# A change to a kernel

A Trainium2 kernel in Tile for eight cores. Each change is traced through the code before it is run; then its result is given, and at the end why.

## The inputs

From the reference program:

~~~python
D_MODEL = 1024
BATCH = 1
SEQ = 2048
DEPTH = 1
POOL_WINDOWS = (2, 4, 8, 16)
POOL_GROUPS = len(POOL_WINDOWS)
POOL_GROUP_DIM = D_MODEL // 8
POOL_WIDTH = POOL_GROUPS * POOL_GROUP_DIM
HGRN_HEAD_DIM = 128
HGRN_HEADS = D_MODEL // HGRN_HEAD_DIM
HGRN_WIDTH = HGRN_HEADS * HGRN_HEAD_DIM
CHUNK = 64
NORM_EPS = 1e-6
IN_SIZES = (POOL_WIDTH, POOL_WIDTH, HGRN_WIDTH, HGRN_WIDTH, HGRN_WIDTH, HGRN_WIDTH, D_MODEL, D_MODEL)
IN_WIDTH = sum(IN_SIZES)
kernel_name = "hybrid_pool_hgrn2_gated_block"
_drawn_inputs = setup_float32
def setup_float32(seed: int = 0) -> dict:
    key = jax.random.key(0)
    ks = jax.random.split(key, 16)
    L, D = DEPTH, D_MODEL
    nrm = jax.random.normal
    return {
        "x": nrm(ks[0], (BATCH, SEQ, D), jnp.float32),
        "c": nrm(ks[1], (BATCH, D), jnp.float32),
        "w_ada": nrm(ks[2], (L, D, 3 * D), jnp.float32) * (0.5 * D ** -0.5),
        "b_ada": nrm(ks[3], (L, 3 * D), jnp.float32) * 0.02,
        "g_pre": 1.0 + 0.02 * nrm(ks[4], (L, D), jnp.float32),
        "g_post": 1.0 + 0.02 * nrm(ks[5], (L, D), jnp.float32),
        "w_in": nrm(ks[6], (L, D, IN_WIDTH), jnp.float32) * D ** -0.5,
        "pool_w": nrm(ks[7], (L, POOL_GROUPS, POOL_GROUP_DIM, POOL_GROUP_DIM), jnp.float32) * POOL_GROUP_DIM ** -0.5,
        "pool_scale": 1.0 + 0.02 * nrm(ks[8], (L, POOL_WIDTH), jnp.float32),
        "lb_logits": nrm(ks[9], (L, HGRN_WIDTH), jnp.float32),
        "hgrn_norm_g": 1.0 + 0.02 * nrm(ks[10], (L, HGRN_HEAD_DIM), jnp.float32),
        "w_pool_o": nrm(ks[11], (L, POOL_WIDTH, D), jnp.float32) * POOL_WIDTH ** -0.5,
        "w_hgrn_o": nrm(ks[12], (L, HGRN_WIDTH, D), jnp.float32) * HGRN_WIDTH ** -0.5,
        "w_out": nrm(ks[13], (L, D, D), jnp.float32) * D ** -0.5,
    }
def setup_float32(seed=0):
    import zlib
    import numpy as np
    out = dict(_drawn_inputs(seed))
    spreads = {}
    factors = {'g_pre': 6.838, 'g_post': 22.411, 'pool_scale': 26.62, 'hgrn_norm_g': 64.0}
    for name, (base, spread) in spreads.items():
        noise = np.random.default_rng([zlib.crc32(name.encode()), seed]).standard_normal(out[name].shape)
        drawn = base * np.exp(spread * noise) if base else spread * noise
        out[name] = __import__('jax').numpy.asarray(drawn.astype(out[name].dtype))
    for name, factor in factors.items():
        out[name] = (out[name] * factor).astype(out[name].dtype)
    return out
def setup_inputs():
    return {k: jnp.asarray(v).astype(jnp.bfloat16) for k, v in setup_float32(0).items()}
~~~

## The kernel

This version passes the check below.

~~~python
import ml_dtypes
import numpy as np
import concourse.bass as bass
from concourse import mybir
from concourse.libnrt import PhysicalAddress, get_dma_mask_from_physical, logical_to_physical_core_id
BF = mybir.dt.bfloat16
F32 = mybir.dt.float32
U8 = mybir.dt.uint8
ACT = mybir.ActivationFunctionType
OP = mybir.AluOpType
NCORE = 8
D = 1024
KT = 8
P = 128
HALF = 1024
HALO = 16
EPS = 1e-6
WINDOWS = (2, 4, 8, 16)
MASKED = (1, 2, 4, 8)
def input_shard_spec():
    m = ("core_a", "core_b", "hbm")
    return {"w_ada": (None, None, m)}
def _level_masks():
    out = np.zeros((P, len(MASKED), 8, 64), np.uint8)
    s = np.arange(P)[:, None]
    r = np.arange(64)[None, :]
    for i, b in enumerate(MASKED):
        t = (r // b) * 2 * b + b + r % b
        m = (s // (2 * b) == t // (2 * b)) & (s % (2 * b) < b)
        out[:, i, :, :] = m[:, None, :]
    return out.reshape(P, -1)
def _core_table():
    tab = np.zeros((NCORE, 4 * HALO + 2), np.float32)
    for r in range(NCORE):
        pos = r * P + np.arange(HALO) + 1.0
        for g, w in enumerate(WINDOWS):
            tab[r, g * HALO : (g + 1) * HALO] = 1.0 / np.minimum(pos, w)
        tab[r, 64] = 0.0 if r == 0 else 1.0
        tab[r, 65] = 1.0
    return tab
def kernel(tc, ins, outs):
    nc = tc.nc
    V, S, G, T = nc.vector, nc.scalar, nc.gpsimd, nc.tensor
    out = outs[0]
    ident_d = nc.inline_tensor(np.eye(P, dtype=np.float32).astype(ml_dtypes.bfloat16), name="ident_bf")
    mask_d = nc.inline_tensor(_level_masks(), name="lvl_masks")
    tab_d = nc.inline_tensor(_core_table(), name="core_tab")
    pid = nc.sync.partition_id()
    import contextlib
    with contextlib.ExitStack() as es:
        cst = es.enter_context(tc.sbuf_pool(name="cst", bufs=1))
        wp = es.enter_context(tc.sbuf_pool(name="wp", bufs=1))
        hp = es.enter_context(tc.sbuf_pool(name="hp", bufs=1))
        wk = es.enter_context(tc.sbuf_pool(name="wk", bufs=2))
        pmm = es.enter_context(tc.psum_pool(name="pmm", bufs=3))
        ptr = es.enter_context(tc.psum_pool(name="ptr", bufs=2))
        psc = es.enter_context(tc.psum_pool(name="psc", bufs=2))
        po = es.enter_context(tc.psum_pool(name="po", bufs=1))
        hand = {mybir.EngineType.PE, mybir.EngineType.SP, mybir.EngineType.Activation}
        start = contextlib.ExitStack()
        start.enter_context(tc.manual_schedule(engines=hand | {mybir.EngineType.Pool, mybir.EngineType.DVE}))
        x = ins["x"]
        w_in = ins["w_in"]
        xo = cst.tile([P, 2, D], BF, name="xo")
        xh = cst.tile([2 * HALO, D], BF, name="xh")
        crow = cst.tile([8, P], BF, name="crow")
        brow = cst.tile([3, P], BF, name="brow")
        rows = cst.tile([32, P], BF, name="rows")
        ident = cst.tile([P, P], BF, name="ident")
        masks = cst.tile([P, 4, 512], U8, name="masks")
        tab = cst.tile([P, 66], F32, name="tab")
        mhalf = cst.tile([P, 8], F32, name="mhalf")
        wada = wp.tile([P, KT, 384], BF, name="wada", tag="w8", bufs=6)
        wh = wp.tile([P, KT, 4, P], BF, name="wh")
        wmg = [wp.tile([P, KT, 512], BF, name=f"wmg{i}", tag="w8", bufs=6) for i in range(4)]
        wpv = wp.tile([P, KT, 512], BF, name="wpv", tag="w8", bufs=6)
        wpg = wp.tile([P, KT, 512], BF, name="wpg", tag="w8", bufs=6)
        poolw = wp.tile([P, 4, P], BF, name="poolw")
        wpo = wp.tile([P, 4, D], BF, name="wpo", tag="w8", bufs=6)
        hall = [hp.tile([P, NCORE, KT, P], BF, name=f"hall{h}", tag="h16", bufs=2) for h in range(2)]
        dma = nc.sync.dma_start
        gdma = nc.gpsimd.dma_start
        def after(inst, on):
            tc.add_manual_dep(
                inst.ins,
                on.ins.name,
                mybir.DependencyInfo(mybir.DependencyClass.Sync, mybir.DependencyReason.DATA),
                reason="load order",
            )
            return inst
        def wcols(lo, n):
            return w_in[0, :, lo : lo + n].rearrange("(k p) n -> p k n", p=P)
        def load_wh(j):
            return dma(out=wh[:, :, j, :], in_=w_in[0, :, bass.ds(pid * P + 1024 * (j + 1), P)].rearrange("(k p) n -> p k n", p=P))
        nc.scalar.dma_start(out=ident[:], in_=ident_d[:, :])
        dma(out=crow[:], in_=ins["c"].rearrange("a (k p) -> (a k) p", p=P))
        dma(out=wada[:], in_=ins["w_ada"][0].rearrange("(k p) n -> p k n", p=P))
        dma(out=brow[:], in_=ins["b_ada"][0, bass.ds(pid * 384, 384)].rearrange("(j p) -> j p", p=P))
        dma(out=xo[:, 0, :], in_=x[0, bass.ds(pid * P, P), :])
        dma(out=xo[:, 1, :], in_=x[0, bass.ds(pid * P + HALF, P), :])
        dma(out=xh[0:HALO, :], in_=x[0, bass.ds((pid * P + 2 * HALF - HALO) % (2 * HALF), HALO), :])
        dma(out=xh[HALO:, :], in_=x[0, bass.ds(pid * P + HALF - HALO, HALO), :])
        load_wh(1)
        G.memset(mhalf[:], -0.5)
        gdma(out=rows[0:8, :], in_=ins["g_pre"].rearrange("a (k p) -> (a k) p", p=P))
        gdma(out=rows[8:16, :], in_=ins["g_post"].rearrange("a (k p) -> (a k) p", p=P))
        gdma(out=rows[16:20, :], in_=ins["pool_scale"].rearrange("a (k p) -> (a k) p", p=P))
        gdma(out=rows[20:21, :], in_=ins["hgrn_norm_g"][:, :])
        ada_own = cst.tile([P, 3], F32, name="ada_own")
        adac = cst.tile([P, NCORE, 3], F32, name="adac")
        hts2 = hp.tile([P, 2, KT, P], BF, name="hts2")
        hts = [hts2[:, h] for h in range(2)]
        hpl = hp.tile([P, KT, 2 * P + 2 * HALO], BF, name="hpl")
        hth = hpl[:, :, 2 * P :]
        og = [hp.tile([P, NCORE, P], BF, name=f"og{h}") for h in range(2)]
        ogr = [hp.tile([P, NCORE, P], BF, name=f"ogr{h}") for h in range(2)]
        outb = [hp.tile([P, D], BF, name=f"outb{h}") for h in range(2)]
        ces = contextlib.ExitStack()
        coll = ces.enter_context(
            tc.collective(
                replica_groups=[list(range(NCORE))],
                shared_outs=[adac[:], hall[0][:], hall[1][:], ogr[0][:], ogr[1][:]],
                sems=7,
            )
        )
        sem = coll.sems
        srcs = [xo[:, 0, :], xo[:, 1, :], xh[:]]
        ss = cst.tile([P, 3], F32, name="ss")
        rs = cst.tile([P, 3], F32, name="rs")
        xn = [wk.tile([P, D], BF, name="xn", tag="tmp", bufs=4) for _ in range(2)]
        xn.append(wk.tile([P, D], BF, name="xn", tag="sc"))
        xp = {}
        def square(i):
            n = P if i < 2 else 2 * HALO
            sq = wk.tile([P, D], BF, name="sq", tag="tmp", bufs=4)
            S.activation(sq[0:n, :], srcs[i], ACT.Square, scale=1.0 / 32, accum_out=ss[0:n, i : i + 1])
        def rstd(i):
            V.tensor_scalar_add(rs[:, i : i + 1], ss[:, i : i + 1], EPS)
            G.tensor_tensor(rs[:, i : i + 1], rs[:, i : i + 1], mhalf[:, 0:1], OP.pow)
        def normed(i):
            n = P if i < 2 else 2 * HALO
            V.tensor_scalar(xn[i][0:n, :], srcs[i], rs[0:n, i : i + 1], None, OP.mult)
            for a in range(2):
                xp[i, a] = (ptr if i != 1 else psc).tile([P, 4, n], BF, name="xp", tag="tr" if i != 1 else "sc")
                for k in range(4):
                    kk = 4 * a + k
                    T.transpose(xp[i, a][:, k, :], xn[i][0:n, kk * P : (kk + 1) * P], ident[0:n, 0:n])
        def modulate(i, a, ks=range(4)):
            dst = hts[i] if i < 2 else hth
            for k in ks:
                k = 4 * a + k
                src = xp[i, a][:, k % 4, :]
                if a:
                    S.activation(dst[:, k, :], src, ACT.Identity, bias=adaf[:, k : k + 1], scale=am[:, k : k + 1])
                else:
                    V.tensor_scalar(dst[:, k, :], src, am[:, k : k + 1], adaf[:, k : k + 1], OP.mult, OP.add)
        def spread(h, part, sg_):
            inc = coll.remote_dma_broadcast_einops(hall[h][:, :, part, :], hts[h][:, part, :], remote_sem=sg_, repeat="R p k f -> S p R k f")
            coll.wait_inc(sg_, inc, acquire=[hall[h][:, :, part, :]])
        def spin(n):
            for _ in range(n):
                wt = psc.tile([P, 512], F32, name="wt", tag="sc")
                T.matmul(wt[:, 0:P], ident[:], ident[:], start=True, stop=True)
        def warm(n):
            for _ in range(n):
                wt = psc.tile([P, 512], F32, name="wt", tag="sc")
                T.matmul(wt[:], wada[:, 0, 0:P], wada[:, 0:4, 0:P], start=True, stop=True)
        V.memset(ss[:], 1.0)
        ccp = ptr.tile([P, 8], BF, name="ccp", tag="tr")
        T.transpose(ccp[:], crow[:], ident[0:8, 0:8])
        spin(14)
        ccol = cst.tile([P, 8], F32, name="ccol")
        V.tensor_copy(ccol[:], ccp[:])
        csig = cst.tile([P, 8], F32, name="csig")
        S.activation(csig[:], ccol[:], ACT.Sigmoid)
        cact = cst.tile([P, 8], BF, name="cact")
        V.tensor_mul(cact[:], ccol[:], csig[:])
        adap = po.tile([P, 4], F32, name="adap", tag="o")
        for j in range(3):
            for k in range(KT):
                T.matmul(adap[:, j : j + 1], wada[:, k, j * P : (j + 1) * P], cact[:, k : k + 1], start=k == 0, stop=k == KT - 1)
        bp = ptr.tile([P, 4], BF, name="bp", tag="tr")
        T.transpose(bp[:, 0:3], brow[:], ident[0:3, 0:3])
        colp = pmm.tile([P, 32], BF, name="colp", tag="mm")
        T.transpose(colp[:, 0:21], rows[0:21, :], ident[0:21, 0:21])
        bcol = cst.tile([P, 3], F32, name="bcol")
        V.tensor_copy(bcol[:], bp[:, 0:3])
        square(0)
        square(1)
        ada_done = V.tensor_add(ada_own[:], adap[:, 0:3], bcol[:])
        for i in range(2):
            after(dma(out=wmg[0][:, :, i * 256 : (i + 1) * 256], in_=wcols(5120 + 256 * i, 256)), ada_done)
        inc = coll.remote_dma_broadcast_einops(adac[:], ada_own[:], remote_sem=sem[0], repeat="R p j -> S p R j")
        coll.wait_inc(sem[0], inc, acquire=[adac[:]])
        cols = cst.tile([P, 32], F32, name="cols")
        V.tensor_copy(cols[:, 0:21], colp[:, 0:21])
        warm(5)
        rstd(0)
        normed(0)
        rstd(1)
        normed(1)
        adaf = adac[:].rearrange("p r j -> p (r j)")
        am = cst.tile([P, 8], F32, name="am")
        V.scalar_tensor_tensor(am[:], adaf[:, 8:16], 1.0, cols[:, 0:8], OP.add, OP.mult)
        modulate(0, 0)
        spread(0, slice(0, 4), sem[1])
        modulate(0, 1, range(0, 2))
        spread(0, slice(4, 6), sem[5])
        modulate(0, 1, range(2, 4))
        spread(0, slice(6, 8), sem[6])
        mark = cst.tile([P, 1], BF, name="mark")
        begun = V.tensor_copy(mark[:], hts[0][:, 7, 0:1])
        after(load_wh(0), begun)
        load_wh(2)
        load_wh(3)
        modulate(1, 0)
        modulate(1, 1)
        gates = hp.tile([P, 16, 2, P], BF, name="gates")
        def gate_half(h):
            mg = pmm.tile([P, 4, P], F32, name="mg", tag="mm")
            for i in range(4):
                for k in range(KT):
                    T.matmul(mg[:, i, :], wmg[0][:, k, i * P : (i + 1) * P], hts[h][:, k, :], start=k == 0, stop=k == KT - 1)
            S.activation(gates[:, 0:4, h, :], mg[:], ACT.Sigmoid)
        def gate_group(i, j):
            mg = pmm.tile([P, 2, 2, P], F32, name="mg", tag="mm")
            for m in range(2):
                for k in range(KT):
                    T.matmul(mg[:, m], wmg[i][:, k, (2 * j + m) * P : (2 * j + m + 1) * P], hts2[:, :, k, :], start=k == 0, stop=k == KT - 1)
            lo = 4 * i + 2 * j
            S.activation(gates[:, lo : lo + 2], mg[:], ACT.Sigmoid)
        square(2)
        gate_half(0)
        gate_half(1)
        rstd(2)
        normed(2)
        modulate(2, 0)
        modulate(2, 1)
        dma(out=masks[:], in_=mask_d[:, :].rearrange("p (l n) -> p l n", l=4))
        dma(out=tab[:], in_=tab_d[bass.ds(pid, 1), :].partition_broadcast(P))
        hold = cst.tile([P, 1], BF, name="hold")
        for h in range(2):
            V.tensor_copy(hpl[:, :, h * P : (h + 1) * P], hts[h])
        held = G.tensor_copy(hold[:], hth[:, 0, 0:1])
        spread(1, slice(0, KT), sem[2])
        after(dma(out=wpv[:], in_=wcols(0, 512)), held)
        dma(out=wmg[1][:], in_=wcols(5632, 512))
        dma(out=wpg[:], in_=wcols(512, 512))
        dma(out=poolw[:], in_=ins["pool_w"][0].rearrange("g c d -> c g d"))
        dma(out=wmg[2][:], in_=wcols(6144, 512))
        dma(out=wmg[3][:], in_=wcols(6656, 512))
        dma(out=wpo[:], in_=ins["w_pool_o"][0].rearrange("(k p) n -> p k n", p=P))
        start.close()
        es.enter_context(tc.manual_schedule(engines=hand))
        gpb = cst.tile([P, D], BF, name="gpb")
        def gate_vector():
            gp = cst.tile([P, 8], BF, name="gp")
            V.tensor_mul(gp[:], adaf[:, 16:24], cols[:, 8:16])
            gpr = wk.tile([P, 8, P], BF, name="gpr", tag="tmp", bufs=4)
            V.tensor_copy(gpr[:], gp[:].unsqueeze(2).to_broadcast([P, 8, P]))
            for n in range(2):
                gpp = pmm.tile([P, 512], F32, name="gpp", tag="mm")
                for k in range(4):
                    T.matmul(gpp[:, k * P : (k + 1) * P], gpr[:, 4 * n + k, :], ident[:], start=True, stop=True)
                S.copy(gpb[:, n * 512 : (n + 1) * 512], gpp[:])
        class Head:
            pass
        CL = 2
        def chunks(tl, n):
            return tl[:, n * 512 : (n + 1) * 512].rearrange("p (g t c) -> p g c t", t=P, c=CL)
        def by_group(ps):
            return ps[:].rearrange("p (g c) t -> p g c t", c=CL)
        def chunk(tl, cc):
            return tl[:].rearrange("p (g t c) -> p g t c", t=P, c=CL)[:, cc // CL, :, cc % CL]
        def head_tiles(h):
            s = Head()
            s.h = h
            s.zf = {}
            s.q0 = wk.tile([P, HALF], BF, name="q0")
            s.qs = wk.tile([P, HALF], BF, name="qs")
            s.ks = wk.tile([P, HALF], BF, name="ks")
            s.ff = wk.tile([P, HALF], F32, name="ff")
            s.fb = wk.tile([P, HALF], BF, name="fb")
            s.vt = wk.tile([P, 8, P], BF, name="vt")
            s.sg = wk.tile([P, 8, P], BF, name="sg")
            return s
        def zf_part(s, n, ks):
            if ks[0] == 0:
                s.zf[n] = pmm.tile([P, 4, P], F32, name="zf", tag="mm")
            for k in ks:
                T.matmul(s.zf[n][:], wh[:, k, 1, :], hall[s.h][:, 4 * n : 4 * n + 4, k, :], start=k == 0, stop=k == KT - 1)
        def zf_group(s, n, ks=range(KT)):
            zf_part(s, n, ks)
            zf = s.zf[n]
            ms = slice(512 * n, 512 * n + 512)
            S.activation(chunks(s.ff, n), by_group(zf), ACT.Sigmoid)
            S.activation(chunks(s.ks, n), by_group(zf), ACT.Sigmoid, scale=-1.0)
            V.tensor_scalar_max(s.fb[:, ms], s.ff[:, ms], 1e-30)
            G.tensor_scalar_max(s.ff[:, ms], s.ff[:, ms], 1e-30)
            if n == 1:
                s.tf = [s.ff]
                s.tb = [s.fb]
                b = 2
                while b <= P:
                    tv = s.tf[-1][:].rearrange("p (n two c) -> p n two c", two=2, c=CL)
                    tn = wk.tile([P, HALF // b], F32, name=f"t{b}", bufs=1)
                    G.tensor_tensor(tn[:].rearrange("p (n c) -> p n c", c=CL), tv[:, :, 0, :], tv[:, :, 1, :], OP.mult)
                    s.tf.append(tn)
                    b *= 2
        def zq_group(s, n):
            zq = pmm.tile([P, 4, P], F32, name="zq", tag="mm")
            for k in range(KT):
                T.matmul(zq[:], wh[:, k, 0, :], hall[s.h][:, 4 * n : 4 * n + 4, k, :], start=k == 0, stop=k == KT - 1)
            sgq = wk.tile([P, 4, P], F32, name="sgq", tag="tmp", bufs=4)
            S.activation(sgq[:], zq[:], ACT.Sigmoid)
            V.tensor_mul(chunks(s.q0, n), by_group(zq), by_group(sgq))
            if n == 1:
                V.tensor_mul(s.qs[:], s.q0[:], s.fb[:])
        def zv_group(s, c2):
            zv = pmm.tile([P, 2, 256], F32, name="zv", tag="mm")
            for j in range(2):
                for k in range(KT):
                    T.matmul(zv[:, j, :], hall[s.h][:, 2 * c2 + j, k, :], wh[:, k, 2:4, :], start=k == 0, stop=k == KT - 1)
            S.copy(s.vt[:, 2 * c2 : 2 * c2 + 2, :], zv[:, :, 0:P])
            sgg = wk.tile([P, 2, P], F32, name="sgg")
            S.activation(sgg[:], zv[:, :, P:], ACT.Sigmoid)
            zg = wk.tile([P, 2, P], F32, name="zg")
            S.copy(zg[:], zv[:, :, P:])
            G.tensor_mul(s.sg[:, 2 * c2 : 2 * c2 + 2, :], zg[:], sgg[:])
        carry = [None]
        def attention(s):
            h = s.h
            sc = wk.tile([P, 8, P], BF, name="sc")
            scf = sc[:].rearrange("p c t -> p (c t)")
            for n in range(2):
                p0 = psc.tile([P, 4, P], F32, name="p0", tag="sc")
                for c in range(4):
                    T.matmul(p0[:, c, :], chunk(s.ks, 4 * n + c), chunk(s.q0, 4 * n + c), start=True, stop=True)
                V.tensor_mul(sc[:, 4 * n : 4 * n + 4, :], p0[:], ident[:].unsqueeze(1).to_broadcast([P, 4, P]))
            yield
            b = 1
            li = 0
            while b <= 64:
                m = P // (2 * b)
                mm = m * 8 // CL
                pl = psc.tile([P, 8, 64], F32, name="pl", tag="sc")
                for c in range(8):
                    qv = chunk(s.qs, c).rearrange("p (n two b) -> p n two b", two=2, b=b)[:, :, 1, :]
                    T.matmul(pl[:, c, :], chunk(s.ks, c), qv, start=True, stop=True)
                if b < 64:
                    tb = wk.tile([P, HALF // (2 * b)], BF, name=f"tb{2 * b}", bufs=1)
                    S.copy(tb[:], s.tf[li + 1][:])
                    s.tb.append(tb)
                tv = s.tb[li][:].rearrange("p (n two c) -> p n two c", two=2, c=CL)
                qv = s.qs[:].rearrange("p (n two b c) -> p n two b c", two=2, b=b, c=CL)[:, :, 1]
                kv = s.ks[:].rearrange("p (n two b c) -> p n two b c", two=2, b=b, c=CL)[:, :, 0]
                V.tensor_mul(qv, qv, tv[:, :, 0:1, :].to_broadcast([P, mm, b, CL]))
                V.tensor_mul(kv, kv, tv[:, :, 1:2, :].to_broadcast([P, mm, b, CL]))
                if b <= 8:
                    dst = scf.rearrange("p (n two b) -> p n two b", two=2, b=b)[:, :, 1, :]
                    plv = pl[:].rearrange("p c (n b) -> p (c n) b", b=b)
                    V.copy_predicated(dst, masks[:, li, :].rearrange("p (n b) -> p n b", b=b), plv)
                else:
                    for i in range(m):
                        lo = 2 * b * i
                        S.copy(sc[lo : lo + b, :, lo + b : lo + 2 * b], pl[lo : lo + b, :, b * i : b * i + b])
                b *= 2
                li += 1
                yield
            kp = ptr.tile([P, 8, P], BF, name="kp", tag="tr")
            for c in range(8):
                T.transpose(kp[:, c, :], chunk(s.ks, c), ident[:])
            kt = wk.tile([P, 8, P], BF, name="kt", bufs=1)
            S.copy(kt[:], kp[:])
            yield
            sb = wk.tile([P, 8, P], BF, name="sb", bufs=1)
            last = s.tf[-1]
            for n in range(2):
                ds = ptr.tile([P, 4, P], F32, name="ds", tag="tr")
                for c in range(4):
                    T.matmul(ds[:, c, :], kt[:, 4 * n + c, :], s.vt[:, 4 * n + c, :], start=True, stop=True)
                for c in range(4):
                    cc = 4 * n + c
                    if carry[0] is not None:
                        G.tensor_copy(sb[:, cc, :], carry[0][:])
                    sf = wk.tile([P, P], F32, name="sf", bufs=4)
                    if carry[0] is None:
                        V.tensor_copy(sf[:], ds[:, c, :])
                    else:
                        V.scalar_tensor_tensor(sf[:], carry[0][:], last[:, cc : cc + 1], ds[:, c, :], OP.mult, OP.add)
                    carry[0] = sf
            yield
            so = cst.tile([P, 8], F32, name=f"so{h}")
            yield
            for n in range(2):
                op = (po if n == 0 else ptr).tile([P, 4, P], F32, name="op", tag="o" if n == 0 else "tr")
                for c in range(4):
                    cc = 4 * n + c
                    inter = not (h == 0 and cc == 0)
                    T.matmul(op[:, c, :], sc[:, cc, :], s.vt[:, cc, :], start=True, stop=not inter)
                    if inter:
                        T.matmul(op[:, c, :], chunk(s.qs, cc), sb[:, cc, :], start=False, stop=True)
                osq = wk.tile([P, 4, P], BF, name="osq", tag="tmp", bufs=4)
                for c in range(4):
                    cc = 4 * n + c
                    S.activation(osq[:, c, :], op[:, c, :], ACT.Square, scale=P**-0.5, accum_out=so[:, cc : cc + 1])
                sn = slice(4 * n, 4 * n + 4)
                G.tensor_scalar_add(so[:, sn], so[:, sn], EPS)
                G.tensor_tensor(so[:, sn], so[:, sn], mhalf[:, 0:4], OP.pow)
                yield
                yield
                on = wk.tile([P, 4, P], F32, name="on", tag="tmp", bufs=4)
                for c in range(4):
                    S.activation(on[:, c, :], op[:, c, :], ACT.Copy, scale=so[:, 4 * n + c : 4 * n + c + 1])
                G.tensor_mul(og[h][:, sn, :], on[:], s.sg[:, sn, :])
            inc = coll.remote_dma_broadcast_einops(ogr[h][:], og[h][:], remote_sem=sem[3 + h], rearrange="R p S v -> S p R v")
            coll.wait_inc(sem[3 + h], inc, acquire=[ogr[h][:]])
        pa = hp.tile([P, 4, 2 * P], BF, name="pa")
        seg = HALO + P
        pst = {}
        def pool_v(g):
            w = WINDOWS[g]
            pv = pmm.tile([P, 512], F32, name="pv", tag="mm")
            gs = slice(g * P, (g + 1) * P)
            for k in range(KT):
                T.matmul(pv[:, 0 : 2 * P + 2 * HALO], wpv[:, k, gs], hpl[:, k, :], start=k == 0, stop=k == KT - 1)
            u = wk.tile([P, 2, seg], F32, name="u")
            V.tensor_copy(u[:, :, HALO:], pv[:, 0:256].rearrange("p (h t) -> p h t", h=2))
            V.tensor_mul(
                u[:, :, 0:HALO],
                pv[:, 256 : 256 + 2 * HALO].rearrange("p (h t) -> p h t", h=2),
                tab[:, 64:66].unsqueeze(2).to_broadcast([P, 2, HALO]),
            )
            cur = u
            st = 1
            while st < w:
                nx = wk.tile([P, 2, seg], F32, name=f"ws{st}", tag="ws")
                lo = 2 * st - 1
                V.tensor_tensor(nx[:, :, lo:], cur[:, :, lo:], cur[:, :, lo - st : seg - st], OP.add)
                cur = nx
                st *= 2
            pl_ = wk.tile([P, 1, HALO], F32, name="pl_")
            V.tensor_tensor(pl_[:, 0, 0:HALO], cur[:, 0, HALO : 2 * HALO], tab[:, g * HALO : (g + 1) * HALO], OP.mult)
            pb = wk.tile([P, 2, P], BF, name="pb")
            V.scalar_tensor_tensor(pb[:], cur[:, :, HALO:], 1.0 / w, u[:, :, HALO:], OP.mult, OP.subtract)
            V.tensor_sub(pb[:, 0, 0:HALO], pl_[:, 0, 0:HALO], u[:, 0, HALO : 2 * HALO])
            pst[g] = pb
        def pool_g(g):
            gs = slice(g * P, (g + 1) * P)
            pg = pmm.tile([P, 2, P], F32, name="pg", tag="mm")
            for k in range(KT):
                T.matmul(pg[:], wpg[:, k, gs], hts2[:, :, k, :], start=k == 0, stop=k == KT - 1)
            sp = wk.tile([P, 2, P], F32, name="sp")
            S.activation(sp[:], pg[:], ACT.Sigmoid)
            V.tensor_mul(sp[:], sp[:], pg[:])
            pst[g] = (pst[g], sp)
        def pool_p(g):
            pb, sp = pst[g]
            pp = ptr.tile([P, 2, P], F32, name="pp", tag="tr")
            T.matmul(pp[:], poolw[:, g, :], pb[:], start=True, stop=True)
            V.scalar_tensor_tensor(pa[:, g, :], pp[:].rearrange("p h t -> p (h t)"), cols[:, 16 + g : 17 + g], sp[:].rearrange("p h t -> p (h t)"), OP.mult, OP.mult)
        ma = hp.tile([P, 8, 2, P], BF, name="ma")
        def branch_a(j):
            ba = pmm.tile([P, 2, 2, P], F32, name="ba", tag="mm")
            for m in range(2):
                for g in range(4):
                    T.matmul(ba[:, m], wpo[:, g, (2 * j + m) * P : (2 * j + m + 1) * P], pa[:, g, :], start=g == 0, stop=g == 3)
            V.tensor_mul(ma[:, 2 * j : 2 * j + 2], ba[:], gates[:, 2 * j : 2 * j + 2])
        mbs, ots, yps = {}, {}, {}
        def o_in(h):
            gp_ = ptr.tile([P, 8, P], BF, name="gp_", tag="tr")
            for k in range(KT):
                T.transpose(gp_[:, k, :], ogr[h][:, k, :], ident[:])
            ots[h] = wk.tile([P, 8, P], BF, name="ot", tag="omt", bufs=2)
            S.activation(ots[h][:], gp_[:], ACT.Copy, scale=cols[:, 20:21])
            mbs[h] = wk.tile([P, 8, P], BF, name="mb", tag="q0")
        gens = []
        def tick():
            for g in list(reversed(gens)):
                try:
                    next(g)
                except StopIteration:
                    gens.remove(g)
        gate_vector()
        s0 = head_tiles(0)
        for ks in (range(0, 4), range(4, 6)):
            for n in range(2):
                zf_part(s0, n, ks)
        for n in range(2):
            zf_group(s0, n, range(6, 8))
        for n in range(2):
            zq_group(s0, n)
        zv_group(s0, 0)
        gens.append(attention(s0))
        tick()
        for c2 in range(1, 4):
            zv_group(s0, c2)
            tick()
        s1 = head_tiles(1)
        for n in range(2):
            zf_group(s1, n)
            tick()
            zq_group(s1, n)
            tick()
        zv_group(s1, 0)
        gens.append(attention(s1))
        tick()
        for c2 in range(1, 4):
            zv_group(s1, c2)
            tick()
        who = hp.tile([P, KT, D], BF, name="who", tag="h16", bufs=2)
        wout = hp.tile([P, KT, D], BF, name="wout", tag="h16", bufs=2)
        dma(out=who[:], in_=ins["w_hgrn_o"][0].rearrange("(k p) n -> p k n", p=P))
        dma(out=wout[:], in_=ins["w_out"][0].rearrange("(k p) n -> p k n", p=P))
        for step in "V0 m10 G0 V1 m11 P0 G1 V2 m20 P1 G2 V3 m21 P2 G3 m30 O0 m31 P3".split():
            a = int(step[1])
            if step[0] == "V":
                pool_v(a)
            elif step[0] == "G":
                pool_g(a)
            elif step[0] == "P":
                pool_p(a)
                continue
            elif step[0] == "O":
                o_in(a)
                continue
            else:
                gate_group(a, int(step[2]))
            tick()
        while gens:
            tick()
        for j in range(4):
            branch_a(j)
        ces.close()
        recv = [[wp.tile([P, 4, D], BF, name=f"recv{h}{j}", tag="w8", bufs=6) for j in range(2)] for h in range(2)]
        for h in range(2):
            for j in range(2):
                dma(out=recv[h][j][:], in_=x[0, 0:512, :].rearrange("(r p) d -> p r d", p=P))
        gat = es.enter_context(
            tc.collective(replica_groups=[list(range(NCORE))], shared_outs=[recv[h][j][:] for h in range(2) for j in range(2)], sems=12)
        )
        expect = {}
        pieces = ((slice(0, 512), slice(512, 1024)), tuple(slice(i * 256, (i + 1) * 256) for i in range(4)))
        def send(h):
            for arm in tc.SwitchCoreId([mybir.EngineType.Pool], n=128):
                rank = arm.logical % NCORE
                base = arm.logical - rank
                phys = [logical_to_physical_core_id(base + r, arm.node_id_4) for r in range(NCORE)]
                dst = PhysicalAddress.from_phys(phys[0], node_id=arm.node_id_4)
                incs = [bin(get_dma_mask_from_physical(p, phys[0])).count("1") for p in phys]
                j = rank // 4
                if rank > 0:
                    for n, sl in enumerate(pieces[h]):
                        gat.remote_dma(
                            recv[h][j][:, rank % 4, sl],
                            outb[h][:, sl],
                            remote_sem=gat.sems[4 * h + 2 * n + j],
                            pid=dst.pnc,
                            routing_id=dst.rid,
                            dma_engine_mask=get_dma_mask_from_physical(phys[rank], phys[0]),
                        )
                else:
                    if h == 0:
                        gat.wait_entry_barrier(synchronizes=[recv[a][b][:] for a in range(2) for b in range(2)])
                    expect[h] = (sum(incs[1:4]), sum(incs[4:8]))
        def collect(h):
            r0 = h * HALF
            for n, sl in enumerate(pieces[h]):
                for j in range(2):
                    for arm in tc.SwitchCoreId([mybir.EngineType.Pool], n=128):
                        if arm.logical % NCORE == 0:
                            gat.wait_inc(gat.sems[4 * h + 2 * n + j], expect[h][j], acquire=[recv[h][j][:, :, sl]])
            with tc.If(pid == 0):
                for n in range(2):
                    sl = slice(n * 512, (n + 1) * 512)
                    dma(out=out[0, r0 : r0 + P, sl], in_=outb[h][:, sl])
                for sl in pieces[h]:
                    for j in range(2):
                        dst = out[0, r0 + j * 512 : r0 + (j + 1) * 512, sl].rearrange("(r p) d -> p r d", p=P)
                        lo = 1 - j
                        dma(out=dst[:, lo:, :], in_=recv[h][j][:, lo:, sl])
        def branch_b(h, n):
            bb = pmm.tile([P, 4, P], F32, name="bb", tag="mm")
            for i in range(4):
                for k in range(KT):
                    T.matmul(bb[:, i, :], who[:, k, (4 * n + i) * P : (4 * n + i + 1) * P], ots[h][:, k, :], start=k == 0, stop=k == KT - 1)
            tm = wk.tile([P, 4, P], BF, name="tm", tag="tmp", bufs=4)
            V.tensor_mul(tm[:], bb[:], gates[:, 8 + 4 * n : 12 + 4 * n, h, :])
            V.tensor_add(mbs[h][:, 4 * n : 4 * n + 4, :], tm[:], ma[:, 4 * n : 4 * n + 4, h, :])
        banks = ((0, 512), (512, 256), (768, 256))
        def project(h, n, ks):
            lo, w = banks[n]
            if ks[0] == 0:
                yps[h, n] = (psc if n < 2 else pmm).tile([P, w], F32, name="yp", tag="sc" if n < 2 else "mm")
            for k in ks:
                T.matmul(yps[h, n][:], mbs[h][:, k, :], wout[:, k, lo : lo + w], start=k == 0, stop=k == KT - 1)
        def finish(h):
            ys = wk.tile([P, 3], F32, name="ys")
            yr = wk.tile([P, 1], F32, name="yr")
            yt = wk.tile([P, D], F32, name="yt", tag="ff")
            for n, (lo, w) in enumerate(banks):
                yp = yps[h, n]
                ysq = wk.tile([P, 512], BF, name="ysq", tag="tmp", bufs=4)
                S.activation(ysq[:, 0:w], yp[:], ACT.Square, scale=1.0 / 32, accum_out=ys[:, n : n + 1])
                if n == 1:
                    V.tensor_scalar(yr[:], ys[:, 0:1], ys[:, 1:2], EPS, OP.add, OP.add)
                elif n == 2:
                    G.tensor_tensor(yr[:], yr[:], ys[:, 2:3], OP.add)
                    G.tensor_tensor(yr[:], yr[:], mhalf[:, 0:1], OP.pow)
                V.tensor_mul(yt[:, lo : lo + w], yp[:], gpb[:, lo : lo + w])
            for sl in pieces[h]:
                V.scalar_tensor_tensor(outb[h][:, sl], yt[:, sl], yr[:], xo[:, h, sl], OP.mult, OP.add)
            send(h)
            collect(h)
        lo4, hi4 = range(0, 4), range(4, 8)
        for h in range(2):
            branch_b(h, 0)
            branch_b(h, 1)
            if h == 0:
                o_in(1)
            for ks in (lo4, hi4):
                for n in range(3):
                    project(h, n, ks)
            finish(h)
~~~

## The check

Each version is built for the chip and then run in the instruction-level simulator with its race detector on. The run must end, and the outputs must be finite and agree with the reference within bounds. A version can fail by a data race, a semaphore race, a deadlock, NaN or inf, wrong values, a read of memory that it has not written, or a refusal by the build. The simulator fills memory that was never written with NaN and refuses most reads of bytes that still belong to an earlier tile. Tile gives a tile its slot at its first write; tiles of one tag take their slots in the order in which the code first writes them, while other ready work may be reordered; a deadlock over slots is found when the kernel is built. The race detector takes semaphore waits and drains, with what follows from them, as order. Queue order serves between TensorE's matmuls and transposes, except in the row-tile case below; on another engine it does not order a compute instruction's write after an earlier compute instruction's read, whatever the distance. It also counts as data races, when nothing orders them, two engines on one PSUM bank and 32-partition quadrant, reads included; two matmuls from different row tiles of one tiling mode into one bank and quadrant; and two Pool instructions in which different Q7 cores both read or both write the same 16 partitions, the cores being counted from each operand's start partition. A wait on an engine's compute instruction covers its earlier compute instructions. Most reads of SBUF or PSUM bytes last written under another tensor's name are refused, padding included.

## Change 1, to the kernel above

~~~diff
--- before.py
+++ after.py
@@ -29,6 +29,9 @@
         m = (s // (2 * b) == t // (2 * b)) & (s % (2 * b) < b)
         out[:, i, :, :] = m[:, None, :]
     return out.reshape(P, -1)
+def _same_token():
+    i = np.arange(P)
+    return (i[:, None] % 64 == i[None, :] % 64).astype(np.float32)
 def _core_table():
     tab = np.zeros((NCORE, 4 * HALO + 2), np.float32)
     for r in range(NCORE):
@@ -44,6 +47,7 @@
     out = outs[0]
     ident_d = nc.inline_tensor(np.eye(P, dtype=np.float32).astype(ml_dtypes.bfloat16), name="ident_bf")
     mask_d = nc.inline_tensor(_level_masks(), name="lvl_masks")
+    pair_d = nc.inline_tensor(_same_token(), name="same_token")
     tab_d = nc.inline_tensor(_core_table(), name="core_tab")
     pid = nc.sync.partition_id()
     import contextlib
@@ -70,6 +74,10 @@
         masks = cst.tile([P, 4, 512], U8, name="masks")
         tab = cst.tile([P, 66], F32, name="tab")
         mhalf = cst.tile([P, 8], F32, name="mhalf")
+        epsb = cst.tile([P, 1], F32, name="epsb")
+        pair = cst.tile([P, P], F32, name="pair")
+        x2 = cst.tile([P, 2, 512], BF, name="x2")
+        gp2 = cst.tile([P, 512], BF, name="gp2")
         wada = wp.tile([P, KT, 384], BF, name="wada", tag="w8", bufs=6)
         wh = wp.tile([P, KT, 4, P], BF, name="wh")
         wmg = [wp.tile([P, KT, 512], BF, name=f"wmg{i}", tag="w8", bufs=6) for i in range(4)]
@@ -102,6 +110,7 @@
         dma(out=xh[HALO:, :], in_=x[0, bass.ds(pid * P + HALF - HALO, HALO), :])
         load_wh(1)
         G.memset(mhalf[:], -0.5)
+        G.memset(epsb[:], EPS)
         gdma(out=rows[0:8, :], in_=ins["g_pre"].rearrange("a (k p) -> (a k) p", p=P))
         gdma(out=rows[8:16, :], in_=ins["g_post"].rearrange("a (k p) -> (a k) p", p=P))
         gdma(out=rows[16:20, :], in_=ins["pool_scale"].rearrange("a (k p) -> (a k) p", p=P))
@@ -114,7 +123,6 @@
         hth = hpl[:, :, 2 * P :]
         og = [hp.tile([P, NCORE, P], BF, name=f"og{h}") for h in range(2)]
         ogr = [hp.tile([P, NCORE, P], BF, name=f"ogr{h}") for h in range(2)]
-        outb = [hp.tile([P, D], BF, name=f"outb{h}") for h in range(2)]
         ces = contextlib.ExitStack()
         coll = ces.enter_context(
             tc.collective(
@@ -512,6 +520,15 @@
         wout = hp.tile([P, KT, D], BF, name="wout", tag="h16", bufs=2)
         dma(out=who[:], in_=ins["w_hgrn_o"][0].rearrange("(k p) n -> p k n", p=P))
         dma(out=wout[:], in_=ins["w_out"][0].rearrange("(k p) n -> p k n", p=P))
+        dma(out=pair[:], in_=pair_d[:, :])
+        for g in range(2):
+            for e in range(2):
+                dma(
+                    out=x2[64 * e : 64 * e + 64, g, :],
+                    in_=x[0, bass.ds(pid * P + HALF + 64 * g, 64), 512 * e : 512 * e + 512],
+                )
+        for e in range(2):
+            G.tensor_copy(gp2[64 * e : 64 * e + 64, :], gpb[64 * e : 64 * e + 64, 512 * e : 512 * e + 512])
         for step in "V0 m10 G0 V1 m11 P0 G1 V2 m20 P1 G2 V3 m21 P2 G3 m30 O0 m31 P3".split():
             a = int(step[1])
             if step[0] == "V":
@@ -532,16 +549,26 @@
         for j in range(4):
             branch_a(j)
         ces.close()
-        recv = [[wp.tile([P, 4, D], BF, name=f"recv{h}{j}", tag="w8", bufs=6) for j in range(2)] for h in range(2)]
-        for h in range(2):
+        outb = [
+            wk.tile([P, D], BF, name="outb0", tag="qs"),
+            wk.tile([P, 512], BF, name="outb1", tag="ks"),
+            wk.tile([P, 512], BF, name="outb2", tag="fb"),
+        ]
+        recv = [[wp.tile([P, 4, D], BF, name=f"recv0{j}", tag="w8", bufs=6)[:] for j in range(2)]]
+        for g in range(1, 3):
+            both = wp.tile([P, 2, 4, 512], BF, name=f"recv{g}", tag="w8", bufs=6)
+            recv.append([both[:, j] for j in range(2)])
+        for j in range(2):
+            dma(out=recv[0][j], in_=x[0, 0:512, :].rearrange("(r p) d -> p r d", p=P))
+        for g in range(1, 3):
             for j in range(2):
-                dma(out=recv[h][j][:], in_=x[0, 0:512, :].rearrange("(r p) d -> p r d", p=P))
+                dma(out=recv[g][j], in_=x[0, 0:512, 0:512].rearrange("(r p) d -> p r d", p=P))
         gat = es.enter_context(
-            tc.collective(replica_groups=[list(range(NCORE))], shared_outs=[recv[h][j][:] for h in range(2) for j in range(2)], sems=12)
+            tc.collective(replica_groups=[list(range(NCORE))], shared_outs=[t for pr_ in recv for t in pr_], sems=12)
         )
         expect = {}
-        pieces = ((slice(0, 512), slice(512, 1024)), tuple(slice(i * 256, (i + 1) * 256) for i in range(4)))
-        def send(h):
+        pieces = [[slice(0, 512), slice(512, 1024)], [slice(0, 256), slice(256, 512)], [slice(0, 256), slice(256, 512)]]
+        def send(g):
             for arm in tc.SwitchCoreId([mybir.EngineType.Pool], n=128):
                 rank = arm.logical % NCORE
                 base = arm.logical - rank
@@ -550,35 +577,47 @@
                 incs = [bin(get_dma_mask_from_physical(p, phys[0])).count("1") for p in phys]
                 j = rank // 4
                 if rank > 0:
-                    for n, sl in enumerate(pieces[h]):
+                    for n, sl in enumerate(pieces[g]):
                         gat.remote_dma(
-                            recv[h][j][:, rank % 4, sl],
-                            outb[h][:, sl],
-                            remote_sem=gat.sems[4 * h + 2 * n + j],
+                            recv[g][j][:, rank % 4, sl],
+                            outb[g][:, sl],
+                            remote_sem=gat.sems[4 * g + 2 * n + j],
                             pid=dst.pnc,
                             routing_id=dst.rid,
                             dma_engine_mask=get_dma_mask_from_physical(phys[rank], phys[0]),
                         )
                 else:
-                    if h == 0:
-                        gat.wait_entry_barrier(synchronizes=[recv[a][b][:] for a in range(2) for b in range(2)])
-                    expect[h] = (sum(incs[1:4]), sum(incs[4:8]))
-        def collect(h):
-            r0 = h * HALF
-            for n, sl in enumerate(pieces[h]):
+                    if g == 0:
+                        gat.wait_entry_barrier(synchronizes=[t for pr_ in recv for t in pr_])
+                    expect[g] = (sum(incs[1:4]), sum(incs[4:8]))
+        def collect(g):
+            for n, sl in enumerate(pieces[g]):
                 for j in range(2):
                     for arm in tc.SwitchCoreId([mybir.EngineType.Pool], n=128):
                         if arm.logical % NCORE == 0:
-                            gat.wait_inc(gat.sems[4 * h + 2 * n + j], expect[h][j], acquire=[recv[h][j][:, :, sl]])
+                            gat.wait_inc(gat.sems[4 * g + 2 * n + j], expect[g][j], acquire=[recv[g][j][:, :, sl]])
             with tc.If(pid == 0):
-                for n in range(2):
-                    sl = slice(n * 512, (n + 1) * 512)
-                    dma(out=out[0, r0 : r0 + P, sl], in_=outb[h][:, sl])
-                for sl in pieces[h]:
-                    for j in range(2):
-                        dst = out[0, r0 + j * 512 : r0 + (j + 1) * 512, sl].rearrange("(r p) d -> p r d", p=P)
-                        lo = 1 - j
-                        dma(out=dst[:, lo:, :], in_=recv[h][j][:, lo:, sl])
+                if g == 0:
+                    for sl in pieces[0]:
+                        dma(out=out[0, 0:P, sl], in_=outb[0][:, sl])
+                    for sl in pieces[0]:
+                        for j in range(2):
+                            dst = out[0, j * 512 : (j + 1) * 512, sl].rearrange("(r p) d -> p r d", p=P)
+                            lo = 1 - j
+                            dma(out=dst[:, lo:, :], in_=recv[0][j][:, lo:, sl])
+                else:
+                    lo_t = 64 * (g - 1)
+                    whole = out[0, HALF:, :].rearrange("(r p) d -> p r d", p=P)[lo_t : lo_t + 64]
+                    for e in range(2):
+                        dma(out=whole[:, 0, 512 * e : 512 * e + 512], in_=outb[g][64 * e : 64 * e + 64, :])
+                    for sl in pieces[g]:
+                        for j in range(2):
+                            for e in range(2):
+                                lo = 1 - j
+                                dma(
+                                    out=whole[:, 4 * j + lo : 4 * j + 4, 512 * e + sl.start : 512 * e + sl.stop],
+                                    in_=recv[g][j][64 * e : 64 * e + 64, lo:, sl],
+                                )
         def branch_b(h, n):
             bb = pmm.tile([P, 4, P], F32, name="bb", tag="mm")
             for i in range(4):
@@ -594,31 +633,77 @@
                 yps[h, n] = (psc if n < 2 else pmm).tile([P, w], F32, name="yp", tag="sc" if n < 2 else "mm")
             for k in ks:
                 T.matmul(yps[h, n][:], mbs[h][:, k, :], wout[:, k, lo : lo + w], start=k == 0, stop=k == KT - 1)
-        def finish(h):
+        def finish():
             ys = wk.tile([P, 3], F32, name="ys")
             yr = wk.tile([P, 1], F32, name="yr")
             yt = wk.tile([P, D], F32, name="yt", tag="ff")
             for n, (lo, w) in enumerate(banks):
-                yp = yps[h, n]
+                yp = yps[0, n]
                 ysq = wk.tile([P, 512], BF, name="ysq", tag="tmp", bufs=4)
                 S.activation(ysq[:, 0:w], yp[:], ACT.Square, scale=1.0 / 32, accum_out=ys[:, n : n + 1])
                 if n == 1:
                     V.tensor_scalar(yr[:], ys[:, 0:1], ys[:, 1:2], EPS, OP.add, OP.add)
                 elif n == 2:
-                    G.tensor_tensor(yr[:], yr[:], ys[:, 2:3], OP.add)
-                    G.tensor_tensor(yr[:], yr[:], mhalf[:, 0:1], OP.pow)
+                    S.activation(yr[:], ys[:, 2:3], ACT.Sqrt, bias=yr[:])
                 V.tensor_mul(yt[:, lo : lo + w], yp[:], gpb[:, lo : lo + w])
-            for sl in pieces[h]:
-                V.scalar_tensor_tensor(outb[h][:, sl], yt[:, sl], yr[:], xo[:, h, sl], OP.mult, OP.add)
-            send(h)
-            collect(h)
+            V.reciprocal(yr[:], yr[:])
+            for sl in pieces[0]:
+                V.scalar_tensor_tensor(outb[0][:, sl], yt[:, sl], yr[:], xo[:, 0, sl], OP.mult, OP.add)
+            send(0)
+            collect(0)
+        def project2(g, n, ks):
+            if ks[0] == 0:
+                yps[g, n] = (psc if g == 1 else pmm).tile([P, 256], F32, name="yq", tag="sc" if g == 1 else "mm")
+            for k in ks:
+                for e in range(2):
+                    T.matmul(
+                        yps[g, n][64 * e : 64 * e + 64, :],
+                        mbs[1][:, k, 64 * (g - 1) : 64 * g],
+                        wout[:, k, 512 * e + 256 * n : 512 * e + 256 * n + 256],
+                        start=k == 0,
+                        stop=k == KT - 1,
+                    )
+        yss, yts = {}, {}
+        def stats(g, n):
+            if n == 0:
+                yss[g] = wk.tile([P, 2], F32, name="yss")
+                yts[g] = wk.tile([P, 512], F32, name="yt2", tag="ff")
+            ysq = wk.tile([P, 512], BF, name="ysq", tag="tmp", bufs=4)
+            S.activation(ysq[:, 0:256], yps[g, n][:], ACT.Square, scale=1.0 / 32, accum_out=yss[g][:, n : n + 1])
+            V.tensor_mul(yts[g][:, 256 * n : 256 * n + 256], yps[g, n][:], gp2[:, 256 * n : 256 * n + 256])
+        def total(g):
+            yps[g, 2] = ptr.tile([P, 1], F32, name="ysum", tag="tr")
+            for n in range(2):
+                T.matmul(yps[g, 2][:], pair[:], yss[g][:, n : n + 1], start=n == 0, stop=n == 1)
+        def apply(g):
+            yr = wk.tile([P, 1], F32, name="yr")
+            S.activation(yr[:], yps[g, 2][:], ACT.Sqrt, bias=epsb[:])
+            V.reciprocal(yr[:], yr[:])
+            for sl in pieces[g]:
+                V.scalar_tensor_tensor(outb[g][:, sl], yts[g][:, sl], yr[:], x2[:, g - 1, sl], OP.mult, OP.add)
+            send(g)
+            collect(g)
         lo4, hi4 = range(0, 4), range(4, 8)
-        for h in range(2):
-            branch_b(h, 0)
-            branch_b(h, 1)
-            if h == 0:
-                o_in(1)
-            for ks in (lo4, hi4):
-                for n in range(3):
-                    project(h, n, ks)
-            finish(h)
+        branch_b(0, 0)
+        branch_b(0, 1)
+        o_in(1)
+        for ks in (lo4, hi4):
+            for n in range(3):
+                project(0, n, ks)
+        finish()
+        branch_b(1, 0)
+        branch_b(1, 1)
+        for ks in (lo4, hi4):
+            for n in range(2):
+                project2(1, n, ks)
+        for n in range(2):
+            stats(1, n)
+        project2(2, 0, lo4)
+        total(1)
+        apply(1)
+        project2(2, 0, hi4)
+        project2(2, 1, range(KT))
+        for n in range(2):
+            stats(2, n)
+        total(2)
+        apply(2)
~~~

### Trace

1. Hunks in order.
- `_same_token` and `pair_d`: a new 128×128 fp32 constant.
- New `cst` tiles `epsb`, `pair`, `x2`, `gp2`.
- `G.memset(epsb[:], EPS)`: one Pool write.
- `outb` leaves `hp`; three tiles replace it, in `wk` tags `qs`, `ks`, `fb`.
- After `wout`: DMAs for `pair` and `x2`, and two Pool copies into `gp2`.
- `recv` becomes four `w8` tiles serving three send groups; `pieces`, `send`, `collect` are re-indexed by `g`.
- `finish` handles half 0 only and uses Sqrt plus reciprocal. `project2`, `stats`, `total`, `apply` handle half 1 as two 64-token groups.

2. Space. Removed from `hp`: 2 × 2048 = 4096 B. Added in `cst`: 512 + 2048 + 1024 + a padded 32 = 3616 B. `yss` adds two small slots of 32 B or so. `outb0` is 2048 B, equal to `qs`; `outb1` and `outb2` are 1024 B in 2048 B slots; `yt2` is 2048 B in a 4096 B `ff` slot. The total does not grow.

3. `recv` slots. `recv0j` is 4 × 1024 × 2 = 8192 B, and `both` is 2 × 4 × 512 × 2 = 8192 B. Four `w8` tiles follow the same eight earlier ones, so slot turnover is as before. Every byte is filled by the preloading DMAs: [128,4,1024] for group 0, [128,4,512] for each half of `both`.

4. Semaphores. Index `4 * g + 2 * n + j`: g=0,n=0,j=0 gives 0; g=1,n=1,j=0 gives 6; g=2,n=1,j=1 gives 11. There are 12, each used by one (g, n, j), so no wait can be met by another stream. `expect[g]` sums ranks 1–3 and 4–7, which matches the senders with `j = rank // 4`. The barrier covers all six views.

5. Output indices. For g=2: `lo_t` = 64, `whole` is [64, 8, 1024]. For j=0, lo=1: `whole[:, 1:4, 512e+sl]` is [64,3,256], and `recv[2][0][64e:64e+64, 1:, sl]` is [64,3,256]. For j=1, lo=0: `whole[:, 4:8, ...]` takes four rows. Rank 0 writes `whole[:, 0, ...]` from `outb[g]`. All 1024 rows of the second half are covered once.

6. Does the half-1 layout agree? `project2` puts tokens 64(g-1)..64g at partitions 64e..64e+63, with columns 512e + 256n. `x2[64e.., g-1]` loads rows `pid * P + HALF + 64 * g` (loop g = 0, 1) and columns 512e; `gp2[64e..]` takes `gpb` columns 512e. `gpb` has identical rows, because each `gpr` block is broadcast along its free axis and multiplied by `ident`. The layouts agree.

7. PSUM flags in `project2`. At k=0 both e=0 and e=1 use `start`. e=0 writes partitions 0–63, e=1 writes 64–127. The Trainium skill's PSUM page limits the clear to the bank and the 32-partition quadrants written, so neither clears the other. Both contract over 128 rows starting at partition 0, hence one row tile, two column tiles; the row-tile collision does not apply. n=0 and n=1 are separate tiles, so separate banks.

8. `total`: `pair` and `yss` are both fp32; `pair` sums partitions p and p±64, and two accumulating matmuls add the two columns. With Square scale 1/32 this is the mean over 1024 columns. `apply` takes sqrt(mean + EPS), then a reciprocal. In `finish`, `yr` = ys0 + ys1 + EPS, then sqrt(ys2 + yr) in place, then the reciprocal. The values are right.

9. Deadlock over PSUM slots? `pmm` with three slots: bb00, bb01, yp(0,2), bb10, bb11, yq(2,0), yq(2,1). yq(2,0) can take the slot of yp(0,2), whose readers are in `finish`, coded earlier. yq(1,0) and yq(1,1) need the two `psc` slots of yp(0,0) and yp(0,1), also freed in `finish`. `total(1)` follows `stats(1, *)` on ACT, which needs only matmuls issued earlier on PE. No cycle. For `wk`, `ff` is taken by s0, s1, `yt`, `yts[1]`, `yts[2]`, each waiting only on an earlier tile; `yr` similarly, three uses of two slots.

10. Pool after `send(0)`: core 0's Pool blocks in `collect(0)`. The Pool adds and powers of `finish` are gone, and no later compute is issued on Pool, so blocking there holds up only later sends and waits. Ranks 1–7 can reach their sends independently.

11. The Pool copies into `gp2` remain:
`G.tensor_copy(gp2[64 * e : 64 * e + 64, :], gpb[64 * e : 64 * e + 64, 512 * e : 512 * e + 512])`.
Their bytes are ready: `S.copy(gpb[...])` ran in `gate_vector`, and Tile orders ACT to Pool. Is the partition split also legal beside the other Pool work? By the check, cores are counted from each operand's start partition. For e=0, cores 0–3 take partitions 0–63, as in any full-width instruction. For e=1 the operands start at 64: core 0 takes 64–79, core 1 takes 80–95, core 2 takes 96–111, core 3 takes 112–127.

12. What stands beside it on Pool? Every other compute instruction there spans 128 partitions from 0: for example `G.tensor_mul(s.sg[...], zg[:], sgg[:])` in `zv_group` earlier, and `G.tensor_copy(sb[:, cc, :], carry[0][:])` and `G.tensor_mul(og[h]...)` in `attention(s1)`, which still run in the tick loop below. In these, core 4 reads and writes partitions 64–79, where the e=1 copy uses core 0. Different cores thus both read and both write the same 16 partitions.

13. Does anything order them? The Trainium skill's GPSIMD page says consecutive Pool instructions are no barrier between Q7 cores; a core goes on to instruction N+1 when its own share of N is done. The e=1 copy depends only on `gpb`, an old ACT result. It shares no bytes with `sb`, `carry`, `sg` or `og`, so Tile has no data dependency that would draw a semaphore wait.

14. Could an indirect wait close it? The readers of `gp2` are the DVE multiplies in `stats`, far later, after both `attention` generators have ended. A following `sb` copy waits on DVE for `carry`, which never depended on `gp2`. So the Pool instructions right after the copy have no path from its completion. Pool is scheduled by Tile here, so the neighbour may differ, but moving the copy only exchanges one full-width neighbour for another. The passing kernel's Pool compute operands all start at partition 0, so it never meets this rule.

15. The two copies against each other: cores 0–3 on 0–63, then on 64–127; no 16-partition block is shared. The conflict is between e=1 and the full-width instructions.

16. Weighing: arithmetic, slots, semaphores and output coverage close. The finding is the e=1 Pool copy starting at partition 64 with no wait between it and full-width Pool work. It is reached on every core, before the tail runs. A remaining doubt is whether a builder-added wait happens to separate the neighbours; no printed line supplies one. The forecast is a data race between Pool instructions on different Q7 cores.

Verdict before the run: it fails with a data race (chance of passing: 20 in 100).

### Result

The version passed the check.

## Why change 1 passed

A near version was refused by the build:

~~~text
ValueError: Not enough space for pool "wk" with 71.75 kb per partition, max_allocated=0 in MemoryType.SB. There was 68.875 kb per partition left
Pool allocated at kernel.py:73
~~~

From that version to this one:

~~~diff
--- before.py
+++ after.py
@@ -124,5 +124,4 @@
         og = [hp.tile([P, NCORE, P], BF, name=f"og{h}") for h in range(2)]
         ogr = [hp.tile([P, NCORE, P], BF, name=f"ogr{h}") for h in range(2)]
-        outb = [hp.tile([P, D], BF, name="outb0"), hp.tile([P, 512], BF, name="outb1"), hp.tile([P, 512], BF, name="outb2")]
         ces = contextlib.ExitStack()
         coll = ces.enter_context(
@@ -551,4 +550,9 @@
             branch_a(j)
         ces.close()
+        outb = [
+            wk.tile([P, D], BF, name="outb0", tag="qs"),
+            wk.tile([P, 512], BF, name="outb1", tag="ks"),
+            wk.tile([P, 512], BF, name="outb2", tag="fb"),
+        ]
         recv = [[wp.tile([P, 4, D], BF, name=f"recv0{j}", tag="w8", bufs=6)[:] for j in range(2)]]
         for g in range(1, 3):
~~~

SBUF space is where the near version broke. It kept `outb` in `hp`: 2048 + 1024 + 1024 = 4096 B. Its message says `wk` needs 71.75 kb with 68.875 kb left, 2.875 kb short.

Here `hp` holds no `outb`, and the tiles take `wk` tags that already exist: `tag="qs"`, `tag="ks"`, `tag="fb"`. These slots are 2048 B each, so 2048, 1024 and 1024 B enlarge none of them. With 4 kb returned, 72.875 kb is left for 71.75 kb, a spare of 1.125 kb. The rule, from the message, is that a pool's slots must fit in what the earlier pools leave.

The borrowed slots are free in time. Each tag has two bufs, first written for `s0` and `s1`, and `while gens:` ends both attentions before `finish()` writes `outb[0]`. No later tile takes these tags.

The Pool copies into `gp2` drew no report. No other Pool instruction printed touches `gpb` or `gp2`. Whether that alone clears them, or an order that Tile emitted, the run does not say. It settles nothing about the chip.

The trace in hindsight. The forecast of step 16 was wrong. What step 13 reads from the code is true: the e=1 copy "shares no bytes with `sb`, `carry`, `sg` or `og`". Steps 14 to 16 then took common partitions plus a missing byte dependency for a conflict, and left only a small doubt.

Step 14's "moving the copy only exchanges one full-width neighbour for another" was assumed, and so was its claim that the Pool instructions right after the copy "have no path from its completion". After `start.close()` only the engines in `hand` are scheduled by hand, and Pool is not among them. The copy's place is therefore the scheduler's, and no printed line fixes its neighbours or the waits around them. The last sentence of step 15, which states the conflict as a fact, rests on the same assumption. The lines could support a suspicion, not a finding said to be "reached on every core".

Step 10's claim that core 0's Pool blocks in `collect(0)` is false too: `gat.wait_inc` there only declares a count and holds no engine; this core's later accesses to the `acquire=` buffer wait.

Step 2 was right and visited the deciding place: 4096 B leave, 3616 B and about 64 B for `yss` enter. It closed the space, yet the trace did not name it as the riskiest point.

To carry over. When a change adds constants to a nearly full SBUF, count the tiles moved out of a pool and check that each fits a dead slot of an existing tag. For a Pool copy starting at partition 64, establish the actual neighbours and waits before forecasting a race.
